# Final RMS norm tail: last token tile's mean moved to GpSimd, norm gains staged in PSUM for VectorE

A Trainium2 kernel in raw Bass, reviewed for correctness before it was run.

## The reference

~~~python
import math
import jax
import jax.numpy as jnp
from jax import lax
import numpy as np
D_MODEL = 1024
BATCH = 1
SEQ = 256
DEPTH = 1
N_ATTN_HEADS = 8
HEAD_DIM = 64
D_ATTN = N_ATTN_HEADS * HEAD_DIM
ROT_DIM = HEAD_DIM // 4
ROPE_THETA = 500000.0
MOBA_BLOCK = 256
MOBA_TOPK = 3
MOBA_Q_CHUNK = 32
N_SSM_HEADS = 16
SSM_HEAD_DIM = 64
D_SSM = N_SSM_HEADS * SSM_HEAD_DIM
SSM_GROUPS = 2
SSM_HEADS_PER_GROUP = N_SSM_HEADS // SSM_GROUPS
D_STATE = 128
CONV_K = 4
SSD_CHUNK = 256
D_CONV = D_SSM + 2 * SSM_GROUPS * D_STATE
DT_MIN = 0.001
DT_MAX = 0.1
D_MIX = D_ATTN + D_SSM
D_IN_PROJ = 3 * D_ATTN + D_SSM + D_CONV + N_SSM_HEADS
SPLIT_POINTS = (D_ATTN, 2 * D_ATTN, 3 * D_ATTN, 3 * D_ATTN + D_SSM, 3 * D_ATTN + D_SSM + D_CONV)
D_FF = 2816
FFN_RESIDUAL_WEIGHT = 0.5
EPS = 1e-6
kernel_name = "hymba_moba_ssd_macaron_layer"
def rms_norm(x, w):
    xf = x.astype(jnp.float32)
    y = xf * lax.rsqrt(jnp.mean(xf * xf, axis=-1, keepdims=True) + EPS)
    return (y * w.astype(jnp.float32)).astype(x.dtype)
def swiglu(h, w1, w3, w2):
    return (jax.nn.silu(h @ w1) * (h @ w3)) @ w2
def pad_seq(t, axis, multiple):
    pad = (-t.shape[axis]) % multiple
    widths = [(0, 0)] * t.ndim
    widths[axis] = (0, pad)
    return jnp.pad(t, widths)
def rotary_tables(seq_len):
    inv_freq = ROPE_THETA ** (-jnp.arange(0, ROT_DIM, 2, dtype=jnp.float32) / ROT_DIM)
    ang = jnp.arange(seq_len, dtype=jnp.float32)[:, None] * inv_freq[None, :]
    return jnp.cos(ang), jnp.sin(ang)
def partial_rotary(t, cos, sin):
    half = ROT_DIM // 2
    tf = t[..., :ROT_DIM].astype(jnp.float32)
    r1, r2 = tf[..., :half], tf[..., half:]
    rot = jnp.concatenate([r1 * cos - r2 * sin, r2 * cos + r1 * sin], axis=-1)
    return jnp.concatenate([rot.astype(t.dtype), t[..., ROT_DIM:]], axis=-1)
def moba_attention(q, k, v):
    Bn, Hn, S, Dh = q.shape
    q, k, v = (pad_seq(t, 2, MOBA_BLOCK) for t in (q, k, v))
    S_pad = q.shape[2]
    nb = S_pad // MOBA_BLOCK
    topk = min(MOBA_TOPK, nb)
    kb = k.reshape(Bn, Hn, nb, MOBA_BLOCK, Dh)
    vb = v.reshape(Bn, Hn, nb, MOBA_BLOCK, Dh)
    k_mean = jnp.mean(kb.astype(jnp.float32), axis=3)
    n_chunks = S_pad // MOBA_Q_CHUNK
    q_chunks = jnp.moveaxis(q.reshape(Bn, Hn, n_chunks, MOBA_Q_CHUNK, Dh), 2, 0)
    b_idx = jnp.arange(Bn)[:, None, None, None]
    h_idx = jnp.arange(Hn)[None, :, None, None]
    scale = Dh ** -0.5
    L = MOBA_BLOCK
    def one_chunk(args):
        q_c, c = args
        q_pos = c * MOBA_Q_CHUNK + jnp.arange(MOBA_Q_CHUNK)
        own = (c * MOBA_Q_CHUNK) // MOBA_BLOCK
        gate = jnp.einsum('bhqd,bhnd->bhqn', q_c.astype(jnp.float32), k_mean)
        fully_past = jnp.arange(nb) < own
        gate = jnp.where(fully_past, gate, -jnp.inf)
        top_val, top_idx = lax.top_k(gate, topk)
        valid = jnp.isfinite(top_val)
        k_sel = kb[b_idx, h_idx, top_idx]
        v_sel = vb[b_idx, h_idx, top_idx]
        s_sel = jnp.einsum('bhqd,bhqjld->bhqjl', q_c, k_sel).astype(jnp.float32) * scale
        s_sel = jnp.where(valid[..., None], s_sel, -jnp.inf).reshape(Bn, Hn, MOBA_Q_CHUNK, topk * L)
        k_own = lax.dynamic_index_in_dim(kb, own, axis=2, keepdims=False)
        v_own = lax.dynamic_index_in_dim(vb, own, axis=2, keepdims=False)
        s_own = jnp.einsum('bhqd,bhld->bhql', q_c, k_own).astype(jnp.float32) * scale
        k_pos = own * MOBA_BLOCK + jnp.arange(MOBA_BLOCK)
        s_own = jnp.where(k_pos[None, :] <= q_pos[:, None], s_own, -jnp.inf)
        p = jax.nn.softmax(jnp.concatenate([s_sel, s_own], axis=-1), axis=-1).astype(v.dtype)
        p_sel = p[..., :topk * L].reshape(Bn, Hn, MOBA_Q_CHUNK, topk, L)
        p_own = p[..., topk * L:]
        return (jnp.einsum('bhqjl,bhqjld->bhqd', p_sel, v_sel)
                + jnp.einsum('bhql,bhld->bhqd', p_own, v_own))
    out = lax.map(one_chunk, (q_chunks, jnp.arange(n_chunks)))
    out = jnp.moveaxis(out, 0, 2).reshape(Bn, Hn, S_pad, Dh)
    return out[:, :, :S]
def causal_depthwise_conv(u, w, b):
    C = u.shape[-1]
    y = lax.conv_general_dilated(u, w[:, None, :].astype(u.dtype), window_strides=(1,),
                                 padding=[(CONV_K - 1, 0)],
                                 dimension_numbers=('NWC', 'WIO', 'NWC'),
                                 feature_group_count=C)
    return y + b
def segsum(a):
    T = a.shape[-1]
    cs = jnp.cumsum(a, axis=-1)
    diff = cs[..., :, None] - cs[..., None, :]
    mask = jnp.tril(jnp.ones((T, T), dtype=bool))
    return jnp.where(mask, diff, -jnp.inf)
def ssd_mixer(z, xBC, dt_raw, conv_w, conv_b, dt_bias, A_log, D_skip, norm_w):
    Bn, S, _ = xBC.shape
    G, R, P, N, Lc = SSM_GROUPS, SSM_HEADS_PER_GROUP, SSM_HEAD_DIM, D_STATE, SSD_CHUNK
    xBC = jax.nn.silu(causal_depthwise_conv(xBC, conv_w, conv_b))
    xs, Bm, Cm = jnp.split(xBC, (D_SSM, D_SSM + G * N), axis=-1)
    dt = jax.nn.softplus(dt_raw.astype(jnp.float32) + dt_bias.astype(jnp.float32))
    A = -jnp.exp(A_log.astype(jnp.float32)).reshape(G, R)
    xs, Bm, Cm, dt = (pad_seq(t, 1, Lc) for t in (xs, Bm, Cm, dt))
    S_pad = xs.shape[1]
    nc = S_pad // Lc
    X = xs.reshape(Bn, nc, Lc, G, R, P)
    Bc = Bm.reshape(Bn, nc, Lc, G, N)
    Cc = Cm.reshape(Bn, nc, Lc, G, N)
    dtc = dt.reshape(Bn, nc, Lc, G, R)
    a = jnp.transpose(dtc * A, (0, 3, 4, 1, 2))
    a_cs = jnp.cumsum(a, axis=-1)
    Xdt = X * dtc[..., None]
    decay_in = jnp.exp(segsum(a))
    CB = jnp.einsum('bclgn,bcsgn->bgcls', Cc, Bc)
    y_diag = jnp.einsum('bgrcls,bcsgrp->bclgrp', CB[:, :, None] * decay_in, Xdt)
    decay_states = jnp.exp(a_cs[..., -1:] - a_cs)
    states = jnp.einsum('bclgn,bgrcl,bclgrp->bcgrpn', Bc, decay_states, Xdt)
    states = jnp.concatenate([jnp.zeros_like(states[:, :1]), states], axis=1)
    a_last = jnp.pad(a_cs[..., -1], ((0, 0), (0, 0), (0, 0), (1, 0)))
    decay_chunk = jnp.exp(segsum(a_last))
    states = jnp.einsum('bgrzc,bcgrpn->bzgrpn', decay_chunk, states)[:, :-1]
    y_off = jnp.einsum('bclgn,bcgrpn,bgrcl->bclgrp', Cc, states, jnp.exp(a_cs))
    y = y_diag + y_off + X * D_skip.astype(jnp.float32).reshape(G, R)[:, :, None]
    y = y.reshape(Bn, S_pad, D_SSM)[:, :S]
    y = y * jax.nn.silu(z.astype(jnp.float32))
    y = rms_norm(y.reshape(Bn, S, G, D_SSM // G), norm_w.reshape(G, D_SSM // G))
    return y.reshape(Bn, S, D_SSM).astype(z.dtype)
def setup_inputs(seed: int = 0) -> dict:
    key = jax.random.key(seed)
    ks = jax.random.split(key, 20)
    f32 = jnp.float32
    def normal(k, shape, scale):
        return jax.random.normal(k, shape, f32) * scale
    def gain(k, shape):
        return 1.0 + 0.02 * jax.random.normal(k, shape, f32)
    dt_init = jnp.exp(jax.random.uniform(ks[9], (DEPTH, N_SSM_HEADS), f32,
                                         math.log(DT_MIN), math.log(DT_MAX)))
    return {
        "x": normal(ks[0], (BATCH, SEQ, D_MODEL), 1.0),
        "ffn1_norm": gain(ks[1], (DEPTH, D_MODEL)),
        "ffn1_w1": normal(ks[2], (DEPTH, D_MODEL, D_FF), D_MODEL ** -0.5),
        "ffn1_w3": normal(ks[3], (DEPTH, D_MODEL, D_FF), D_MODEL ** -0.5),
        "ffn1_w2": normal(ks[4], (DEPTH, D_FF, D_MODEL), D_FF ** -0.5),
        "mix_norm": gain(ks[5], (DEPTH, D_MODEL)),
        "w_in": normal(ks[6], (DEPTH, D_MODEL, D_IN_PROJ), D_MODEL ** -0.5),
        "conv_w": normal(ks[7], (DEPTH, CONV_K, D_CONV), CONV_K ** -0.5),
        "conv_b": normal(ks[8], (DEPTH, D_CONV), 0.01),
        "dt_bias": dt_init + jnp.log(-jnp.expm1(-dt_init)),
        "A_log": jnp.log(jax.random.uniform(ks[10], (DEPTH, N_SSM_HEADS), f32, 1.0, 16.0)),
        "D_skip": 1.0 + 0.1 * jax.random.normal(ks[11], (DEPTH, N_SSM_HEADS), f32),
        "attn_out_norm": gain(ks[12], (DEPTH, D_ATTN)),
        "ssd_out_norm": gain(ks[13], (DEPTH, D_SSM)),
        "w_out": normal(ks[14], (DEPTH, D_MIX, D_MODEL), D_MIX ** -0.5),
        "ffn2_norm": gain(ks[15], (DEPTH, D_MODEL)),
        "ffn2_w1": normal(ks[16], (DEPTH, D_MODEL, D_FF), D_MODEL ** -0.5),
        "ffn2_w3": normal(ks[17], (DEPTH, D_MODEL, D_FF), D_MODEL ** -0.5),
        "ffn2_w2": normal(ks[18], (DEPTH, D_FF, D_MODEL), D_FF ** -0.5),
        "final_norm": gain(ks[19], (D_MODEL,)),
    }
def reference(x, ffn1_norm, ffn1_w1, ffn1_w3, ffn1_w2, mix_norm, w_in, conv_w, conv_b,
              dt_bias, A_log, D_skip, attn_out_norm, ssd_out_norm, w_out,
              ffn2_norm, ffn2_w1, ffn2_w3, ffn2_w2, final_norm):
    Bn, S, _ = x.shape
    cos, sin = rotary_tables(S)
    def heads(t):
        return t.reshape(Bn, S, N_ATTN_HEADS, HEAD_DIM).transpose(0, 2, 1, 3)
    for l in range(DEPTH):
        h = rms_norm(x, ffn1_norm[l])
        x = x + FFN_RESIDUAL_WEIGHT * swiglu(h, ffn1_w1[l], ffn1_w3[l], ffn1_w2[l])
        h = rms_norm(x, mix_norm[l])
        proj = h @ w_in[l]
        q, k, v, z, xBC, dt_raw = jnp.split(proj, SPLIT_POINTS, axis=-1)
        attn = moba_attention(partial_rotary(heads(q), cos, sin),
                              partial_rotary(heads(k), cos, sin), heads(v))
        attn = rms_norm(attn.transpose(0, 2, 1, 3).reshape(Bn, S, D_ATTN), attn_out_norm[l])
        ssd = ssd_mixer(z, xBC, dt_raw, conv_w[l], conv_b[l], dt_bias[l], A_log[l],
                        D_skip[l], ssd_out_norm[l])
        x = x + jnp.concatenate([attn, ssd], axis=-1) @ w_out[l]
        h = rms_norm(x, ffn2_norm[l])
        x = x + FFN_RESIDUAL_WEIGHT * swiglu(h, ffn2_w1[l], ffn2_w3[l], ffn2_w2[l])
    return rms_norm(x, final_norm)
_drawn_inputs = setup_inputs
def setup_inputs(seed=0):
    import zlib
    import numpy as np
    out = dict(_drawn_inputs(seed))
    spreads = {}
    factors = {'ffn1_norm': 4.797,
     'conv_b': 7.336,
     'attn_out_norm': 6.924,
     'ssd_out_norm': 4.88,
     'ffn2_norm': 8.0,
     'final_norm': 2.846}
    for name, (base, spread) in spreads.items():
        noise = np.random.default_rng([zlib.crc32(name.encode()), seed]).standard_normal(out[name].shape)
        drawn = base * np.exp(spread * noise) if base else spread * noise
        out[name] = jnp.asarray(drawn.astype(out[name].dtype))
    for name, factor in factors.items():
        out[name] = (out[name] * factor).astype(out[name].dtype)
    return out
~~~

## The kernel before

This version passed the check below.

Parts that the change does not touch are left out, as marked.

~~~python
from contextlib import ExitStack
import numpy as np
import concourse.bass as bass
from concourse import mybir
P = 128
SEQ, D, F = 256, 1024, 2816
TT = SEQ // P
KD = D // P
HEADS, HD, ROT = 8, 64, 16
D_ATTN = HEADS * HD
SH, SP_, GROUPS = 16, 64, 2
D_SSM = SH * SP_
N_STATE, TAPS = 128, 4
D_CONV = D_SSM + 2 * GROUPS * N_STATE
D_IN = 3 * D_ATTN + D_SSM + D_CONV + SH
D_MIX = D_ATTN + D_SSM
CT = D_CONV // P
EPS = 1e-6
THETA = 500000.0
MASKED = -(2.0 ** 99)
RAW_SLOTS, HALF_SLOTS = 3, 6
HALF = 1024
FT = F // P
FI = FT // 2
WIDE_FROM = 2
DOWN_ORDER = (1, 2, 4, 6, 5, 7, 3)
DOWN_PARTS = (4, 5, 5, 7)
PAIRS = FI - 1
LAST_PAIR = FI - 1
MIX_UNIT0 = 3 * FI
CONV_ORDER = (8, 9, 10, 11, 0, 1, 2, 3, 4, 5, 6, 7)
CHUNKS = ("z0", "q", "k", "z1", "v")
M_CHUNK = {"z0": 0, "q": 16, "k": 20, "z1": 24, "v": 28}
M_CONV, M_OUT = 4, 32
CHUNK_COL = {"q": 0, "k": D_ATTN, "v": 2 * D_ATTN, "z0": 3 * D_ATTN, "z1": 3 * D_ATTN + 512}
OUT_ROWS = (4, 5, 6, 7, 8, 9, 10, 11, 0, 1, 2, 3)
MIX_HALVES = 12 + 4 * len(CHUNKS) + 12
MIX_UNITS = MIX_HALVES // 2
MIX_HALF0 = 4 * FI
MIX_SLOT = (4, 3, 2, 5, 0, 1)
FFN_SLOT = ((0, 1, 3, 5), (0, 1, 2, 5))
SPLIT_LEFT, SPLIT_REST = 4, (2, 3)
# ... lines 43 to 46 left out
P_BANK = {1: 4, 2: 0, 3: 1, 4: 2, 5: 5, 6: 6, 7: 7}
GU_BANK = 3
C_ID, C_TRI, C_COS, C_SIN, C_SEL, C_AHEAD, C_END = 0, 128, 384, 416, 448, 464, 720
LEAST = -3.0e38
DT_ROWS = 3 * SH
# ... lines 52 to 67 left out
def build(nc, x_in, w1s, w3s, w2s, norms, w_in, conv_w, conv_b, dt_bias, A_log, D_skip,
          attn_norm, ssd_norm, w_out, consts, out):
    f32, f32r = mybir.dt.float32, mybir.dt.float32r
    ALU, ACT, AX = mybir.AluOpType, mybir.ActivationFunctionType, mybir.AxisListType
    with ExitStack() as ctx:
        def sb(name, shape, dtype=f32):
            return ctx.enter_context(nc.sbuf_tensor(name, shape, dtype))
        def sem(name):
            return ctx.enter_context(nc.semaphore(name))
# ... lines 77 to 86 left out
        ROW = 96
# ... lines 88 to 98 left out
        cs_heads = nc.dram_tensor("cs_heads", (SH, SEQ), f32, kind="Internal").ap()
# ... lines 100 to 104 left out
        with ExitStack() as ahead_of_kv:
            odd_hi = ahead_of_kv.enter_context(nc.sbuf_tensor("odd_hi", [P, 2, HALF], f32r))
# ... lines 107 to 110 left out
        with ExitStack() as mixer:
            xbc, qT, kT = (mixer.enter_context(nc.sbuf_tensor(name, shape, f32)) for name, shape in (
# ... lines 113 to 115 left out
        with ExitStack() as ahead_of_sums:
            odd_lo = ahead_of_sums.enter_context(nc.sbuf_tensor("odd_lo", [P, 2, HALF], f32r))
# ... lines 118 to 131 left out
        small = sb("small", [P, 2, SH])
        conv_p = sb("conv_p", [P, TAPS + 1, CT])
        wdt = sb("wdt", [P, KD, SH])
        wdt_parts = sb("wdt_parts", [P, KD, DT_ROWS], f32r)
        sumsq = sb("sumsq", [P, 2, 10])
        mean_sq = sb("mean_sq", [P, 10])
        rstd = sb("rstd", [P, 10])
        row_mean = sb("row_mean", [P, 4])
        minus_half = sb("minus_half", [P, 1])
        no_use = sb("no_use", [P, 1])
        eps = sb("eps", [P, 1])
        last_sq = sb("last_sq", [P, 1])
        bias_col = sb("bias_col", [DT_ROWS, 1])
        dtT = sb("dtT", [DT_ROWS, SEQ])
        bank = ctx.enter_context(nc.psum_tensor("bank", [P, 8, 512], f32))
        G_BANK, U_BANK = 4, 5
        PAIR_T_BANK = 6
        T_BANKS = (6, 7)
        ident, tri = cst[:, C_ID:C_ID + P], cst[:, C_TRI:C_TRI + SEQ]
        cos_t = cst[:, C_COS:C_COS + TT * ROT].rearrange("p (t r) -> p t r", t=TT)
        sin_t = cst[:, C_SIN:C_SIN + TT * ROT].rearrange("p (t r) -> p t r", t=TT)
        ahead = cst[:, C_AHEAD:C_AHEAD + SEQ]
        skip16, alog16 = (small[:, j, :] for j in range(2))
        x_loaded = [sem(f"x_loaded{j}") for j in range(2 * TT)]
        ident_loaded = sem("ident_loaded")
        rows_loaded = [[[sem(f"rows_loaded{odd}{kind}{low}") for low in range(2)] for kind in range(2)] for odd in range(2)]
        top_hi_ready = sem("top_hi_ready")
        top_ready = sem("top_ready")
        zeros_ready = sem("zeros_ready")
        ones_ready = sem("ones_ready")
        rows_cleared = sem("rows_cleared")
        norm_spread = sem("norm_spread")
        first_weighed = sem("first_weighed")
        consts_loaded = sem("consts_loaded")
        params_loaded = sem("params_loaded")
        mix_w_loaded = sem("mix_w_loaded")
        norm_loaded = [sem(f"norm_loaded{n}") for n in range(4)]
# ... lines 169 to 196 left out
        raw_odd_loaded = sem("raw_odd_loaded")
        sum_done = sem("sum_done")
        asum_done = sem("asum_done")
        left_hi_ready = sem("left_hi_ready")
        left_ready = sem("left_ready")
        corner_hi_ready = sem("corner_hi_ready")
        corner_ready = sem("corner_ready")
        sum4_hi_ready = sem("sum4_hi_ready")
        sum4_ready = sem("sum4_ready")
        sums_hi_ready = sem("sums_hi_ready")
        sums_ready = sem("sums_ready")
        asum_hi_ready = sem("asum_hi_ready")
        asum_ready = sem("asum_ready")
        last_hi_ready = sem("last_hi_ready")
        last_ready = sem("last_ready")
        pair_copied = sem("pair_copied")
        fold_copied = sem("fold_copied")
        fold_sum = sem("fold_sum")
        folded = sem("folded")
        upper_folded = sem("upper_folded")
        fourth_product = sem("fourth_product")
        halves_copied = sem("halves_copied")
        halves_added = sem("halves_added")
        silu_ready = sem("silu_ready")
        gu_ready = sem("gu_ready")
        gu_hi_ready = sem("gu_hi_ready")
        gu_split = sem("gu_split")
        pair_used = sem("pair_used")
        pair_done = sem("pair_done")
        pair_silu_ready = sem("pair_silu_ready")
        pair_gu_ready = sem("pair_gu_ready")
        pair_T = sem("pair_T")
        acc_ready = sem("acc_ready")
        dve_step = sem("dve_step")
        neg_a_ready = sem("neg_a_ready")
        conv_rows_T = sem("conv_rows_T")
        conv_p_ready = sem("conv_p_ready")
# ... lines 234 to 348 left out
        def _(sp):
            def load_x(t, c):
                cols = slice(c * 512, (c + 1) * 512)
                sp.dma_start(x[:, t, cols], x_in[t * P:(t + 1) * P, cols]).then_inc(x_loaded[2 * t + c], 16)
            load_x(0, 0)
            load_x(0, 1)
# ... lines 355 to 414 left out
            for t, c in ((0, 1), (0, 0), (1, 0)):
# ... lines 416 to 419 left out
                cols = slice(c * 512, (c + 1) * 512)
                sp.dma_start(out[t * P:(t + 1) * P, cols], normed[:, t, cols]).then_inc(out_stored, 16)
            sp.wait_ge(out_stored, 16 * 2 * TT)
        @block.gpsimd
        def _(pool):
            steps = [0]
            def step(ins):
                steps[0] += 1
                ins.then_inc(pool_step, 1)
                pool.wait_ge(pool_step, steps[0])
            pool.memset(cs_rows[:, :, :], 0.0).then_inc(zeros_ready, 1)
            pool.memset(ones_rows[0:ROW, :], 0.0).then_inc(ones_ready, 1)
            pool.wait_ge(zeros_ready, 1)
            pool.memset(ones_rows[ROW:ROW + 1, :], 1.0).then_inc(ones_ready, 1)
            pool.wait_ge(ones_ready, 2)
            pool.memset(eps[:, :], EPS).then_inc(eps_ready, 1)
            step(pool.memset(minus_half[:, :], -0.5))
            step(pool.memset(bias_col[:, :], 0.0))
            def mean_power(n, t):
                r = 2 * (n % 2) + t
                pool.wait_ge(mean_ready, 2 * n + t - 1)
                pool.tensor_tensor(rstd[:, r:r + 1], row_mean[:, r:r + 1], minus_half[:, :], ALU.pow).then_inc(rstd_ready, 1)
            def first_power(t):
                pool.wait_ge(left_mean_ready, t + 1)
                pool.tensor_tensor(rstd[:, t:t + 1], mean_sq[:, t:t + 1], minus_half[:, :], ALU.pow).then_inc(rstd_ready, 1)
            def weigh_first():
                left = slice(0, 512)
                pool.wait_ge(norm_loaded[3], 16)
                pool.wait_ge(x_ready, 9)
                pool.tensor_tensor(normed[:, 0, left], x[:, 0, left], norm_w[:, 1, left], ALU.mult).then_inc(out_weighed, 1)
            def mix_rstd(col, order):
                pool.wait_ge(sq_ready, order)
                m = mean_sq[:, col:col + 1]
                step(pool.tensor_scalar(m, sumsq[:, 0, col:col + 1], 1.0 / 512, EPS, ALU.mult, ALU.add))
                pool.tensor_tensor(rstd[:, col:col + 1], m, minus_half[:, :], ALU.pow).then_inc(rstd_ready, 1)
            def rotate(tok):
                v = tok[:, :, :].rearrange("p t (h d) -> p t h d", h=HEADS)
                for t in range(TT):
                    r = v[:, t, :, 0:ROT]
                    sn = sin_t[:, t, :].unsqueeze(1).to_broadcast([P, HEADS, ROT])
                    cs = cos_t[:, t, :].unsqueeze(1).to_broadcast([P, HEADS, ROT])
                    hr = ROT // 2
                    pool.tensor_tensor(rot_t[:, t, :, 0:hr], r[:, :, hr:ROT], sn[:, :, 0:hr], ALU.mult)
                    step(pool.tensor_tensor(rot_t[:, t, :, hr:ROT], r[:, :, 0:hr], sn[:, :, hr:ROT], ALU.mult))
# ... lines 464 to 481 left out
            def fold_first():
# ... lines 483 to 487 left out
                add(T4, 0, 0)
                pool.wait_ge(fold_sum, 1)
                pool.wait_ge(up_done, looped(0, LAST_PAIR, 1) + 1)
                add(T1, 1, 0)
                pool.wait_ge(fold_sum, 2)
                pool.wait_ge(gu_split, FT)
                add(T1, 1, 1)
            def fold(n):
                for j, (t, c, part) in enumerate(((0, 0, T4), (0, 1, T1), (1, 1, T3), (1, 0, T3))):
# ... lines 497 to 502 left out
                    if j in (1, 2):
                        pool.wait_ge(fold_sum, 4 * n + j)
                    xs = x[:, t, c * 512:(c + 1) * 512]
                    pool.tensor_tensor(xs, w2_sum[:, part, :], xs, ALU.add).then_inc(folded, 1)
            def params_loads():
# ... lines 508 to 513 left out
                pool.wait_ge(first_products, 4)
                pool.dma_start(norm_w[:, 1, :], norms[1].partition_broadcast(P)).then_inc(norm_loaded[1], 16)
                pool.wait_ge(first_products, 6)
                pool.dma_start(mix_w[:, 0:D_ATTN], attn_norm.partition_broadcast(P)).then_inc(mix_w_loaded, 16)
# ... lines 518 to 524 left out
            def cs_spread():
# ... lines 526 to 528 left out
                pool.wait_ge(transposed, 8)
                pool.wait_ge(sq_ready, sq_count(1, 1) + 2)
                pool.wait_ge(cs_stored, 16)
                for j, place in enumerate((norm_w[:, 0, :], norm_w[:, 1, :], normed[:, :, 0:512], z_silu[:, :, 512:1024])):
                    src = cs_heads[4 * j:4 * j + 4, :]
                    src = src.rearrange("a l -> (a l)") if j < 2 else src.rearrange("(t a) l -> t (a l)", t=TT)
                    pool.dma_start(place, src.partition_broadcast(P)).then_inc(cs_loaded[j], 16)
            pool.wait_ge(sq_ready, 2)
            pool.tensor_tensor(mean_sq[:, 0:1], sumsq[:, 0, 0:1], sumsq[:, 1, 0:1], ALU.add).then_inc(left_mean_ready, 1)
            first_power(0)
            pool.wait_ge(sq_ready, 3)
            step(pool.tensor_scalar(sumsq[:, 0, 1:2], sumsq[:, 0, 1:2], EPS, None, ALU.add))
            pool.wait_ge(sq_ready, 4)
            pool.tensor_tensor(mean_sq[:, 1:2], sumsq[:, 0, 1:2], sumsq[:, 1, 1:2], ALU.add).then_inc(left_mean_ready, 1)
            first_power(1)
            pool.wait_ge(first_products, 2)
# ... lines 545 to 554 left out
                    pool.tensor_tensor(
                        normed[:, t, D_ATTN + j * 512:D_ATTN + (j + 1) * 512].rearrange("p (h d) -> p h d", d=SP_),
                        x_tok[:, t, j * 512:(j + 1) * 512].rearrange("p (h d) -> p h d", d=SP_),
                        skip16[:, 8 * j:8 * j + 8].unsqueeze(2).to_broadcast([P, 8, SP_]), ALU.mult).then_inc(skip_ready, 1)
            pool.wait_ge(consts_loaded, 16)
            pool.wait_ge(proj_out, 4)
            rotate(q_tok)
            pool.wait_ge(proj_out, 6)
            rotate(k_tok)
            for j in range(2):
                pool.wait_ge(decay_ready, 4 * (j + 1))
                pool.dma_start(norm_w[:, j, :], norms[2 + j].partition_broadcast(P)).then_inc(norm_loaded[2 + j], 16)
            for col in range(4, 10):
                mix_rstd(col, col + 5)
            for t in range(TT):
                mean_power(2, t)
            fold(1)
            weigh_first()
            for t in range(TT):
                mean_power(3, t)
        @block.scalar
        def _(act):
            def split_hi(slot, src, loaded, count, columns):
                act.wait_ge(loaded, count)
                dst = w_hi[:, slot, :]
                act.activation(by_tile(dst) if columns else dst, src, ACT.Copy).then_inc(hi_ready, 1)
            def ffn_hi(n, i, odd, kind):
                _, slot, src = ffn_half(n, i, odd, kind)
                u0 = FFN_UNIT0[n] + kind
                split_hi(slot, src, raw_loaded[u0 % RAW_SLOTS], i * 16 + loads_count(u0), True)
            def rows_hi(odd, kind, low):
                act.wait_ge(rows_loaded[odd][kind][low], 16)
                act.activation(rows_part(w_hi[:, ffn_half(0, 0, odd, kind)[1], :], low), rows_src(odd, kind, low),
                               ACT.Copy).then_inc(hi_ready if low else top_hi_ready, 1)
            def first_scale(t):
                act.wait_ge(first_weighed, t + 1)
                act.wait_ge(rstd_ready, t + 1)
                left = normed[:, t, 0:512]
                act.activation(left, left, ACT.Identity, scale=rstd[:, t:t + 1]).then_inc(scaled_left, 1)
            def mix_hi(m):
                if m == 0:
# ... lines 596 to 612 left out
            def first_square(t, c):
                act.wait_ge(x_loaded[2 * t + c], 16)
                cols = slice(c * 512, (c + 1) * 512)
                act.activation(x_tok[:, t, cols], x[:, t, cols], ACT.Square, scale=D ** -0.5,
                               accum_out=sumsq[:, c, t:t + 1]).then_inc(sq_ready, 1)
            def square_x(n, t, c):
                square_part(n, t, c)
                if c == 0:
                    left_mean(n, t)
                else:
                    full_mean(n, t)
            def square_part(n, t, c):
                act.wait_ge(x_ready, 4 * (n - 1) + 2 * t + c + 1)
                cols, r = slice(c * 512, (c + 1) * 512), 2 * (n % 2) + t
                act.activation(z_silu[:, t, cols], x[:, t, cols], ACT.Square, scale=D ** -0.5,
                               accum_out=sumsq[:, c, r:r + 1]).then_inc(sq_ready, 1)
            def left_mean(n, t):
                r = 2 * (n % 2) + t
                act.wait_ge(eps_ready, 1)
                act.wait_ge(sq_ready, sq_count(n, t) + 1)
                act.activation(mean_sq[:, r:r + 1], sumsq[:, 0, r:r + 1], ACT.Identity,
                               bias=eps[:, :]).then_inc(left_mean_ready, 1)
            def full_mean(n, t):
                r = 2 * (n % 2) + t
                act.wait_ge(sq_ready, sq_count(n, t) + 2)
                act.wait_ge(left_mean_ready, 2 * n + t + 1)
                act.activation(row_mean[:, r:r + 1], sumsq[:, 1, r:r + 1], ACT.Identity,
                               bias=mean_sq[:, r:r + 1]).then_inc(mean_ready, 1)
            def square_last():
                for j in range(2):
                    act.wait_ge(x_ready, 12 + j)
                    cols = slice(512 + j * SEQ, 512 + (j + 1) * SEQ)
                    act.activation(z_silu[:, 1, cols], x[:, 1, cols], ACT.Square, scale=D ** -0.5,
                                   accum_out=last_sq[:, :] if j else sumsq[:, 1, 3:4]).then_inc(sq_ready, 1)
                    act.wait_ge(sq_ready, sq_count(3, 1) + 2 + j)
                    if j == 0:
                        act.wait_ge(left_mean_ready, 8)
                        act.activation(mean_sq[:, 3:4], sumsq[:, 1, 3:4], ACT.Identity,
                                       bias=mean_sq[:, 3:4]).then_inc(left_mean_ready, 1)
                    else:
                        act.wait_ge(left_mean_ready, 9)
                        act.activation(row_mean[:, 3:4], last_sq[:, :], ACT.Identity,
                                       bias=mean_sq[:, 3:4]).then_inc(mean_ready, 1)
            def scale_out():
                act.wait_ge(out_weighed, 1)
                act.wait_ge(rstd_ready, rstd_count(3) + 1)
                left = normed[:, 0, 0:512]
                act.activation(left, left, ACT.Identity, scale=rstd[:, 2:3]).then_inc(first_out, 1)
            def scale_right(n, t):
                act.wait_ge(weighed, weighed_count(n, t))
                act.wait_ge(rstd_ready, rstd_count(n) + t + 1)
                r, right = 2 * (n % 2) + t, normed[:, t, 512:1024]
                act.activation(right, right, ACT.Identity, scale=rstd[:, r:r + 1]).then_inc(
                    last_out if (n, t) == (3, 1) else scaled_right, 1)
            def hT_hi_part(count, bank_n, row, t):
                act.wait_ge(transposed, count)
                act.activation(hT_hi[:, row:row + 4, t * P:(t + 1) * P],
                               bank[:, bank_n, :].rearrange("p (k c) -> p k c", k=4), ACT.Copy).then_inc(hT_hi_ready, 1)
            def norm_hi(n, t):
                for j in range(2):
                    hT_hi_part(hT_count(n) + 2 * t + j + 1, T_BANKS[j], 4 * j, t)
            def left_hi(n, i, odd):
# ... lines 675 to 678 left out
                act.activation(in_two(w_hi[:, SPLIT_LEFT, :]), w2_blocks(n, odd)[:, 0:3:2, :],
                               ACT.Copy).then_inc(left_hi_ready, 1)
            def sum4_hi(n, i):
                p = PAIRS * n + i
                act.wait_ge(sum_done, p * 3 + 3)
                if not (isinstance(p, int) and p == 0):
                    act.wait_ge(first_products, p)
                act.activation(w_hi[:, SPLIT_REST[n], 0:512], w2_sum[:, T4, :], ACT.Copy).then_inc(sum4_hi_ready, 1)
            def sums_hi_part(n, i):
                p = PAIRS * n + i
                if not (isinstance(p, int) and p == 0):
                    act.wait_ge(second_products, p)
                act.wait_ge(sum_done, p * 3 + 2)
                act.activation(sums_hi[:, :, :], w2_sum[:, 0:3, :], ACT.Copy).then_inc(sums_hi_ready, 1)
            def corner_hi(n, i, odd):
                p = PAIRS * n + i
                w2_wait(act, n, i, odd)
                if not (isinstance(p, int) and p == 0):
                    act.wait_ge(second_products, p)
                act.activation(w_hi[:, SPLIT_REST[n], 512:1024], w2_blocks(n, odd)[:, 3, :], ACT.Copy).then_inc(corner_hi_ready, 1)
            def asum_hi_part(n, i):
                p = PAIRS * n + i
                if not (isinstance(p, int) and p == 0):
                    act.wait_ge(second_products, p)
                act.wait_ge(asum_done, p * 4 + 4)
                act.activation(asum_hi[:, :, :], asum, ACT.Copy).then_inc(asum_hi_ready, 1)
            def second_hi(n, i, odd):
                sums_hi_part(n, i)
                corner_hi(n, i, odd)
                asum_hi_part(n, i)
            def last_hi(n, j):
                w2_wait(act, n, FI - 1, 0)
                act.activation(in_two(w_hi[:, FFN_SLOT[n][j], :]), w2_blocks(n, 0)[:, 2 * j:2 * j + 2, :],
                               ACT.Copy).then_inc(last_hi_ready, 1)
            def fold_copy(n):
                act.wait_ge(first_products, PAIRS * (n + 1))
                act.wait_ge(sum4_ready, PAIRS * (n + 1))
                act.activation(w2_sum[:, T4, :], bank[:, P_BANK[1], :], ACT.Copy, scale=0.5).then_inc(fold_copied, 1)
            def silu(n, i, odd):
                f = looped(n, i, odd)
                act.wait_ge(up_done, f + 1)
                act.activation(silu_g, bank[:, GU_BANK, 0:SEQ], ACT.Silu).then_inc(silu_ready, 1)
            def copy_halves(n, i, odd, kind):
# ... lines 722 to 727 left out
                act.activation(halves[:, kind, :, :].rearrange("p j l -> p (j l)"), bank[:, GU_BANK, :],
                               ACT.Copy).then_inc(halves_copied, 1)
            def silu_sum(n, i, odd):
                act.wait_ge(halves_added, wide_tile(n, i, odd) + 1)
                act.activation(silu_g, silu_g, ACT.Silu).then_inc(silu_ready, 1)
            def product_hi(n, i, odd, cols=SEQ):
                if odd == 0:
                    act.wait_ge(first_products, PAIRS * n + i)
                act.wait_ge(gu_ready, looped(n, i, odd) + 1)
                if n == 0 and odd and is_last(i):
                    act.wait_ge(last_products, 2)
                act.activation(gu_parts(n, i, odd)[0][:, 0:cols], gu[:, odd, 0:cols], ACT.Copy).then_inc(gu_hi_ready, 1)
            def ffn_step(n, i, parity):
                copy_halves(n, i, 0, 0)
# ... lines 742 to 935 left out
            def probsT_out(h):
                act.wait_ge(probsT_done, h + 1)
                act.activation(probsT[:, h, :], bank[:, probs_bank(h), 0:384], ACT.Copy).then_inc(probsT_ready, 1)
            for t in range(TT):
                chunk_out("z0", t, ACT.Silu, z_silu[:, :, 0:512])
# ... lines 941 to 943 left out
            act.wait_ge(dtT_done, 1)
            act.activation(dtT[:, :], bank[0:DT_ROWS, 7, 0:SEQ], ACT.Identity, bias=bias_col[:, :]).then_inc(dtT_ready, 1)
            for m in range(5, MIX_HALVES):
                if m < 17:
# ... lines 948 to 973 left out
                if m == 13:
                    for g in range(GROUPS):
                        act.wait_ge(cb_done, g + 1)
                        act.activation(cb[:, g, :], bank[:, 4 + g, 0:384], ACT.Copy).then_inc(cb_ready, 1)
                if m == 17:
                    x_tok_out(0)
# ... lines 980 to 1015 left out
                if m == 40:
                    for kind in range(2):
                        act.wait_ge(half_used, 39 + kind)
                        ffn_hi(1, 0, 0, kind)
            for kind in range(2):
                act.wait_ge(pv_done, HEADS)
                act.activation(by_tile(odd_hi[:, kind, :]), odd_src(kind), ACT.Copy).then_inc(hi_ready, 1)
            square_x(2, 0, 0)
            square_x(2, 0, 1)
            scale_right(2, 0)
            norm_hi(2, 0)
            square_x(2, 1, 0)
            square_x(2, 1, 1)
            scale_right(2, 1)
            act.wait_ge(half_used, 41)
            ffn_hi(1, 1, 0, 0)
            norm_hi(2, 1)
            ffn_steps(1)
            for c in range(2):
                square_x(3, 0, c)
            square_x(3, 1, 0)
            square_last()
            scale_out()
            scale_right(3, 1)
            act.wait_ge(last_out, 1)
            act.dma_start(out[P:2 * P, 512:1024], normed[:, 1, 512:1024]).then_inc(out_stored, 16)
        @block.vector
        def _(dve):
            steps = [0]
            def step(ins):
                steps[0] += 1
                ins.then_inc(dve_step, 1)
                dve.wait_ge(dve_step, steps[0])
            def split_lo(half, columns):
                h, slot, src = half
                dve.wait_ge(hi_ready, h + 1)
                hi, lo = w_hi[:, slot, :].bitcast(f32), w_lo[:, slot, :]
                if columns:
                    hi, lo = by_tile(hi), by_tile(lo)
# ... lines 1055 to 1063 left out
            def update_x(n, t, c):
                dve.wait_ge(acc_ready, 4 * (n - 1) + 2 * t + c + 1)
                if n == 1:
                    if t:
                        dve.wait_ge(fold_sum, 3 + c)
                    elif c:
                        dve.wait_ge(upper_folded, 2)
                    else:
                        dve.wait_ge(folded, 1)
                if n == 3:
                    if c:
                        dve.wait_ge(fold_sum, 7 + t)
                    else:
                        dve.wait_ge(folded, 3 * t + 4)
                xs = x[:, t, c * 512:(c + 1) * 512]
                dve.scalar_tensor_tensor(xs, bank[:, 2 * t + c, :], 1.0 if n == 2 else 0.5, xs,
                                         ALU.mult, ALU.add).then_inc(x_ready, 1)
            def update_last():
                dve.wait_ge(fold_sum, 8)
                for j in range(2):
                    dve.wait_ge(acc_ready, 12 + j)
                    cols = slice(512 + j * SEQ, 512 + (j + 1) * SEQ)
                    xs = x[:, 1, cols]
                    dve.scalar_tensor_tensor(xs, bank[:, P_BANK[1] if j else 3, 0:SEQ], 0.5, xs, ALU.mult, ALU.add).then_inc(x_ready, 1)
            def scale_both(n, t):
                norm_half(n, t, 0).then_inc(scaled_left, 1)
                norm_half(n, t, 1).then_inc(scaled_right, 1)
            def first_weigh(t):
                dve.wait_ge(norm_spread, 1)
                left = slice(0, 512)
                dve.tensor_tensor(normed[:, t, left], x[:, t, left], bank[:, 2, :], ALU.mult).then_inc(first_weighed, 1)
            def rows_lo(odd, kind, low):
                slot, order = ffn_half(0, 0, odd, kind)[1], 2 * odd + kind + 1
                dve.wait_ge(hi_ready if low else top_hi_ready, order)
                return dve.tensor_tensor(rows_part(w_lo[:, slot, :], low), rows_src(odd, kind, low),
                                         rows_part(w_hi[:, slot, :].bitcast(f32), low), ALU.subtract)
            def weigh_x(n, t, c):
                if t == 0:
                    dve.wait_ge(norm_loaded[n], 16)
                dve.wait_ge(x_ready, 4 * (n - 1) + 2 * t + c + 1 + (n + t + c == 5))
                cols = slice(c * 512, (c + 1) * 512)
                dve.tensor_tensor(normed[:, t, cols], x[:, t, cols], norm_w[:, n % 2, cols], ALU.mult).then_inc(weighed, 1)
            def scale_left(n, t):
                dve.wait_ge(weighed, weighed_count(n, t) - 1)
                dve.wait_ge(rstd_ready, rstd_count(n) + t + 1)
                r, left = 2 * (n % 2) + t, normed[:, t, 0:512]
                dve.tensor_scalar(left, left, rstd[:, r:r + 1], None, ALU.mult).then_inc(scaled_left, 1)
            def norm_half(n, t, c):
                if t == 0:
                    dve.wait_ge(norm_loaded[n], 16)
                dve.wait_ge(rstd_ready, rstd_count(n) + t + 1)
                r, cols = 2 * (n % 2) + t, slice(c * 512, (c + 1) * 512)
                return dve.scalar_tensor_tensor(normed[:, t, cols], x[:, t, cols], rstd[:, r:r + 1], norm_w[:, n % 2, cols],
                                                ALU.mult, ALU.mult)
            def hT_lo_part(count, bank_n, row, t):
                dve.wait_ge(hT_hi_ready, count)
                part = slice(t * P, (t + 1) * P)
                dve.tensor_tensor(hT_lo[:, row:row + 4, part],
                                  bank[:, bank_n, :].rearrange("p (k c) -> p k c", k=4),
                                  hT_hi[:, row:row + 4, part].bitcast(f32), ALU.subtract).then_inc(hT_ready, 1)
            def norm_lo(n, t):
                for j in range(2):
                    hT_lo_part(hT_count(n) + 2 * t + j + 1, T_BANKS[j], 4 * j, t)
            def pair_sums(n, i, odd):
                left_sums(n, i, odd)
                middle_sum(n, i, odd)
            def left_sums(n, i, odd):
                p, w = PAIRS * n + i, w2_blocks(n, odd)
                w2_wait(dve, n, i, odd)
                if not (isinstance(p, int) and p == 0):
                    dve.wait_ge(sums_ready, p)
                dve.tensor_tensor(w2_sum[:, T1:T3 + 1, :], w[:, 1:4:2, :], w[:, 0:2, :], ALU.subtract).then_inc(sum_done, 1)
            def middle_sum(n, i, odd):
# ... lines 1137 to 1159 left out
            def operand_sum(n, i, k):
# ... lines 1161 to 1170 left out
                else:
                    dve.wait_ge(asum_done, p * 4 + order)
                dve.tensor_tensor(asum[:, k, :], left, right, op).then_inc(asum_done, 1)
            def left_lo(n, i, odd):
                dve.wait_ge(left_hi_ready, PAIRS * n + i + 1)
# ... lines 1176 to 1201 left out
            def fold_sums(n):
# ... lines 1203 to 1205 left out
                dve.scalar_tensor_tensor(w2_sum[:, T1, :], bank[:, P_BANK[6], :], 0.5, w2_sum[:, T4, :],
                                         ALU.mult, ALU.add).then_inc(fold_sum, 1)
                dve.wait_ge(fold_sum, 4 * n + 1)
                dve.wait_ge(last_products, 3 * n + 3)
                dve.scalar_tensor_tensor(w2_sum[:, T3, :], bank[:, P_BANK[7], :], 0.5, w2_sum[:, T1, :],
                                         ALU.mult, ALU.add).then_inc(fold_sum, 1)
            def fold_first():
                def add(j, t, c, done):
# ... lines 1214 to 1218 left out
                dve.scalar_tensor_tensor(w2_sum[:, T1, :], bank[:, P_BANK[6], :], 0.5, w2_sum[:, T4, :],
                                         ALU.mult, ALU.add).then_inc(fold_sum, 1)
                dve.wait_ge(last_products, 2)
                add(5, 0, 1, upper_folded)
# ... lines 1223 to 1480 left out
            def ssd_gate(g):
                cols = slice(D_ATTN + 512 * g, D_ATTN + 512 * (g + 1))
                for t in range(TT):
                    dve.wait_ge(y_added, 2 * g + t + 1)
                    dve.wait_ge(proj_out, 8 if g else 2)
                    dve.tensor_tensor(normed[:, t, cols], normed[:, t, cols], z_silu[:, t, 512 * g:512 * (g + 1)],
                                      ALU.mult).then_inc(gated, 1)
            def mix_scale(col, cols, count):
                dve.wait_ge(mix_w_loaded, 32)
                for t in range(TT):
                    dve.wait_ge(rstd_ready, count + t + 1)
                    dve.scalar_tensor_tensor(normed[:, t, cols], normed[:, t, cols], rstd[:, col + t:col + t + 1],
                                             mix_w[:, cols], ALU.mult, ALU.mult).then_inc(scaled, 1)
            def score_max(h):
                dve.wait_ge(scores_done, h + 1)
# ... lines 1496 to 1500 left out
                step(dve.tensor_tensor_reduce(kept[:, 128:384], s[:, 128:384], ahead[:, :], 1.0, LEAST,
                                              ALU.add, ALU.max, row_max[:, h, 1:2]))
                dve.tensor_scalar(row_bias[:, h, :], row_max[:, h, :], -(HD ** -0.5), None, ALU.mult).then_inc(max_ready, 1)
            def attention_out():
                dve.wait_ge(probs_ready, 2 * HEADS)
# ... lines 1506 to 1571 left out
            update_x(2, 0, 1)
            weigh_x(2, 0, 1)
            scale_left(2, 0)
            odd_split_lo(1)
            norm_lo(2, 0)
            update_x(2, 1, 0)
            update_x(2, 1, 1)
            weigh_x(2, 1, 0)
            weigh_x(2, 1, 1)
            scale_left(2, 1)
            norm_lo(2, 1)
            ffn_steps(1)
            fold_right(1, 0)
            update_x(3, 0, 0)
            update_x(3, 0, 1)
            fold_right(1, 1)
            update_x(3, 1, 0)
            update_last()
            dve.wait_ge(norm_loaded[3], 16)
            weigh_x(3, 1, 1)
            norm_half(3, 0, 1).then_inc(scaled_right, 1)
            norm_half(3, 1, 0).then_inc(scaled_left, 1)
        @block.tensor
        def _(pe):
            def three(dst, lhs, rhs, start, stop):
                pe.matmul(dst, lhs[0], rhs[0], start=start, stop=False, skip_group_check=True)
                pe.matmul(dst, lhs[0], rhs[1], start=False, stop=False, skip_group_check=True)
                return pe.matmul(dst, lhs[1], rhs[0], start=False, stop=stop, skip_group_check=True)
            def hT(k, part):
                return hT_hi[:, k, part], hT_lo[:, k, part]
            def w_cols(slot, k):
                return tuple(w[:, slot, k * P:(k + 1) * P] for w in (w_hi, w_lo))
            def tok(t):
                return slice(t * P, (t + 1) * P)
            def columns_product(slot, dst, part=slice(0, SEQ), tiles=range(KD)):
                for k in tiles:
                    last = three(dst[:, part], w_cols(slot, k), hT(k, part), k == 0, k == KD - 1)
                return last
# ... lines 1610 to 2094 left out
_INS = ["x", "ffn1_norm", "ffn1_w1", "ffn1_w3", "ffn1_w2", "mix_norm", "w_in", "conv_w", "conv_b",
        "dt_bias", "A_log", "D_skip", "attn_out_norm", "ssd_out_norm", "w_out",
        "ffn2_norm", "ffn2_w1", "ffn2_w3", "ffn2_w2", "final_norm"]
def kernel(**inputs):
# ... lines 2099 to 2102 left out
    for name in _INS + ["shape_constants"]:
# ... lines 2104 to 2110 left out
        t[name] = nc.dram_tensor(f"in_{name}", a.shape, mybir.dt.from_np(a.dtype), kind="ExternalInput").ap()
    out = nc.dram_tensor("out_x", (SEQ, D), mybir.dt.float32, kind="ExternalOutput").ap()
# ... lines 2113 to 2119 left out
~~~

## The change

The change shortens the end of the kernel, where the last token tile passes through the final RMS norm. GpSimd now adds up the partial sums of squares and takes the power itself in `last_power`, which replaces a chain of small ScalarE activations. ScalarE copies the final gains into PSUM banks 6 and 7 once those banks have been folded. VectorE's last multiplies then take one SBUF tensor and one PSUM tensor, so they no longer compete with GpSimd for the shared SBUF read port.

~~~diff
--- before.py
+++ after.py
@@ -146,8 +146,9 @@
         bank = ctx.enter_context(nc.psum_tensor("bank", [P, 8, 512], f32))
         G_BANK, U_BANK = 4, 5
         PAIR_T_BANK = 6
         T_BANKS = (6, 7)
+        NORM_BANKS = (6, 7)
         ident, tri = cst[:, C_ID:C_ID + P], cst[:, C_TRI:C_TRI + SEQ]
         cos_t = cst[:, C_COS:C_COS + TT * ROT].rearrange("p (t r) -> p t r", t=TT)
         sin_t = cst[:, C_SIN:C_SIN + TT * ROT].rearrange("p (t r) -> p t r", t=TT)
         ahead = cst[:, C_AHEAD:C_AHEAD + SEQ]
@@ -211,8 +212,9 @@
         last_ready = sem("last_ready")
         pair_copied = sem("pair_copied")
         fold_copied = sem("fold_copied")
         fold_sum = sem("fold_sum")
+        norm_copied = sem("norm_copied")
         folded = sem("folded")
         upper_folded = sem("upper_folded")
         fourth_product = sem("fourth_product")
         halves_copied = sem("halves_copied")
@@ -441,8 +443,16 @@
                 pool.tensor_tensor(rstd[:, r:r + 1], row_mean[:, r:r + 1], minus_half[:, :], ALU.pow).then_inc(rstd_ready, 1)
             def first_power(t):
                 pool.wait_ge(left_mean_ready, t + 1)
                 pool.tensor_tensor(rstd[:, t:t + 1], mean_sq[:, t:t + 1], minus_half[:, :], ALU.pow).then_inc(rstd_ready, 1)
+            def last_power():
+                mean, parts = mean_sq[:, 3:4], (sumsq[:, 1, 3:4], last_sq[:, :])
+                pool.wait_ge(sq_ready, sq_count(3, 1) + 1)
+                step(pool.tensor_scalar(mean, sumsq[:, 0, 3:4], EPS, None, ALU.add))
+                for j in range(2):
+                    pool.wait_ge(sq_ready, sq_count(3, 1) + 2 + j)
+                    step(pool.tensor_tensor(mean, mean, parts[j], ALU.add))
+                pool.tensor_tensor(rstd[:, 3:4], mean, minus_half[:, :], ALU.pow).then_inc(rstd_ready, 1)
             def weigh_first():
                 left = slice(0, 512)
                 pool.wait_ge(norm_loaded[3], 16)
                 pool.wait_ge(x_ready, 9)
@@ -569,10 +579,10 @@
             for t in range(TT):
                 mean_power(2, t)
             fold(1)
             weigh_first()
-            for t in range(TT):
-                mean_power(3, t)
+            mean_power(3, 0)
+            last_power()
         @block.scalar
         def _(act):
             def split_hi(slot, src, loaded, count, columns):
                 act.wait_ge(loaded, count)
@@ -643,17 +653,14 @@
                     act.wait_ge(x_ready, 12 + j)
                     cols = slice(512 + j * SEQ, 512 + (j + 1) * SEQ)
                     act.activation(z_silu[:, 1, cols], x[:, 1, cols], ACT.Square, scale=D ** -0.5,
                                    accum_out=last_sq[:, :] if j else sumsq[:, 1, 3:4]).then_inc(sq_ready, 1)
-                    act.wait_ge(sq_ready, sq_count(3, 1) + 2 + j)
-                    if j == 0:
-                        act.wait_ge(left_mean_ready, 8)
-                        act.activation(mean_sq[:, 3:4], sumsq[:, 1, 3:4], ACT.Identity,
-                                       bias=mean_sq[:, 3:4]).then_inc(left_mean_ready, 1)
-                    else:
-                        act.wait_ge(left_mean_ready, 9)
-                        act.activation(row_mean[:, 3:4], last_sq[:, :], ACT.Identity,
-                                       bias=mean_sq[:, 3:4]).then_inc(mean_ready, 1)
+            def norm_copy():
+                act.wait_ge(norm_loaded[3], 16)
+                act.wait_ge(fold_sum, 6)
+                for c in range(2):
+                    act.activation(bank[:, NORM_BANKS[c], :], norm_w[:, 1, c * 512:(c + 1) * 512],
+                                   ACT.Copy).then_inc(norm_copied, 1)
             def scale_out():
                 act.wait_ge(out_weighed, 1)
                 act.wait_ge(rstd_ready, rstd_count(3) + 1)
                 left = normed[:, 0, 0:512]
@@ -1030,11 +1037,12 @@
             act.wait_ge(half_used, 41)
             ffn_hi(1, 1, 0, 0)
             norm_hi(2, 1)
             ffn_steps(1)
+            norm_copy()
             for c in range(2):
                 square_x(3, 0, c)
-            square_x(3, 1, 0)
+            square_part(3, 1, 0)
             square_last()
             scale_out()
             scale_right(3, 1)
             act.wait_ge(last_out, 1)
@@ -1112,10 +1120,17 @@
                 if t == 0:
                     dve.wait_ge(norm_loaded[n], 16)
                 dve.wait_ge(rstd_ready, rstd_count(n) + t + 1)
                 r, cols = 2 * (n % 2) + t, slice(c * 512, (c + 1) * 512)
-                return dve.scalar_tensor_tensor(normed[:, t, cols], x[:, t, cols], rstd[:, r:r + 1], norm_w[:, n % 2, cols],
+                weights = bank[:, NORM_BANKS[c], :] if n == 3 else norm_w[:, n % 2, cols]
+                return dve.scalar_tensor_tensor(normed[:, t, cols], x[:, t, cols], rstd[:, r:r + 1], weights,
                                                 ALU.mult, ALU.mult)
+            def weigh_last():
+                dve.wait_ge(norm_copied, 2)
+                dve.wait_ge(x_ready, 14)
+                right = slice(512, 1024)
+                dve.tensor_tensor(normed[:, 1, right], x[:, 1, right], bank[:, NORM_BANKS[1], :],
+                                  ALU.mult).then_inc(weighed, 1)
             def hT_lo_part(count, bank_n, row, t):
                 dve.wait_ge(hT_hi_ready, count)
                 part = slice(t * P, (t + 1) * P)
                 dve.tensor_tensor(hT_lo[:, row:row + 4, part],
@@ -1586,10 +1601,9 @@
             update_x(3, 0, 1)
             fold_right(1, 1)
             update_x(3, 1, 0)
             update_last()
-            dve.wait_ge(norm_loaded[3], 16)
-            weigh_x(3, 1, 1)
+            weigh_last()
             norm_half(3, 0, 1).then_inc(scaled_right, 1)
             norm_half(3, 1, 0).then_inc(scaled_left, 1)
         @block.tensor
         def _(pe):
~~~

## The check

The check is the build for the chip, then a run in the instruction-level simulator with its race detector on. The run must end, and the outputs must be finite and agree with the reference within bounds. The ways it can end:

A. it passes
B. a data race: two accesses to the same memory (SBUF, PSUM or DRAM) that nothing orders, a PSUM bank conflict among them
C. a semaphore race: a wait that different increments can meet, or an increment or clear that is not ordered with a wait and can change what the wait sees
D. deadlock or hang: instructions wait on each other for ever, whether the build finds the cycle, the simulator stops, or the run times out
E. NaN or inf turns up in an output or on the way
F. wrong values: finite, but they differ from the reference by more than the check allows
G. a read of memory that was never written or still holds another tile's data, or an access out of bounds
H. the build refuses the kernel: no space, an operand or instruction that the hardware rules do not allow, or a check of the builder such as low-precision accumulation
I. the chip stops the program with an error

## The review, before the run

**`x_ready` against the new wait (least trusted).** `weigh_last` has `dve.wait_ge(x_ready, 14)`. The increments shown come from VectorE:
- `update_x(1, ...)` runs over four blocks and gives 1 to 4. The waits `4 * (n - 1) + 2 * t + c + 1` in `square_part` agree with this.
- `update_x(2, ...)` gives 5 to 8.
- `update_x(3, 0, 0)`, `(3, 0, 1)` and `(3, 1, 0)` give 9, 10 and 11. `weigh_first` waits for 9, which is consistent.
- `update_last` loops `for j in range(2)` and gives 12 and 13.

The total is 13. Two other lines confirm it. `square_last` waits `x_ready, 12 + j`, so 12 and 13 for the same two halves. The replaced call `weigh_x(3, 1, 1)` waited for 8 + 2 + 1 + 1 + (3+1+1 == 5) = 13.

A hidden extra increment before `update_last` would have let `square_last` read a half too early in the version that passed. After `update_last`, the VectorE program holds only `weigh_last` and two `norm_half` calls, and none of them touches `x_ready`. The ends of the ScalarE and GpSimd programs are shown, and neither increments it. Nothing supplies a fourteenth increment.

**What stops.** VectorE blocks in `weigh_last`, so the last `weighed`, `scaled_right` and `scaled_left` increments never come. ScalarE passes `scale_out` but blocks in `scale_right(3, 1)` on `weighed_count(3, 1)`. Its final store is never issued, so SP cannot reach `out_stored` of `16 * 2 * TT`. GpSimd finishes, but it increments nothing that VectorE awaits.

**Banks 6 and 7.** `norm_copy` waits `fold_sum, 6`. With four increments per FFN, 5 is VectorE's read of `P_BANK[6]` and 6 is its read of `P_BANK[7]`, the latter after `last_products`. The updates that follow read banks 0, 1, 2, 3 and 4, and by the fold arithmetic `fold_right` should read bank 5. The final norm needs no transposes. Hidden PE code could still write these banks late, for instance through `PAIR_T_BANK`, but that bank, 6, must hold P6 until the fold, which likely places the pair path early. The Trainium skill's PSUM page demands ordering by bank and quadrant. `fold_sum` gives it before the copy, and `norm_copied, 2` gives it before the VectorE reads.

**Could `norm_copy` itself block?** It follows `ffn_steps(1)` on ScalarE. `fold_sum` 6 needs only work from inside the FFN steps. `norm_loaded[3]` is a GpSimd DMA issued much earlier. Safe.

**`norm_half` for n = 3.** The calls `(3, 0, 1)` and `(3, 1, 0)` come after `weigh_last`, so both banks would be written. `NORM_BANKS[c]` matches the column half. `weigh_first` still reads `norm_w` in SBUF, which stays intact.

**`last_power`.** It waits `sq_count(3, 1) + 1`, `+ 2` and `+ 3`, matching `square_part(3, 1, 0)` and the two activations of `square_last`. Each accumulation goes through `step`, which waits for completion before `mean` is read again. EPS is added once and the scale `D ** -0.5` is in the squares, so the mean is right. `mean_sq[:, 3:4]` was last used for n = 1, ordered through `mean_ready`.

**Other counts.** `mean_ready` now ends at 5, which `mean_power(3, 0)` needs. `left_mean_ready` ends at 7, which `full_mean(3, 0)` needs. `rstd_ready` keeps one increment per tile.

**Operand rules and numerics.** VectorE takes only one PSUM tensor input in each new instruction, all fp32. The ScalarE write to PSUM is fp32. GpSimd touches only SBUF. A Copy of fp32 gains changes no value that matters.

The arithmetic and bank reuse hold up; the threshold 14 does not.

Chances: A 2%, B 2%, C 1%, D 92%, E 0.5%, F 1%, G 0.5%, H 0.5%, I 0.5%.

Forecast: D

## The result

The version deadlocked.

~~~text
DeadlockException: Deadlock detected!
simulate(): machine quiescent with 6 timeline(s) still parked — deadlock:
  core 0 I-1478: parked on SemWait { wait: SyncWait { sync_type: semaphore, id: 145, ant_name: Some("weighed"), wait_mode: sem_ge_imm, wait_value: Some(7), wait_reg: None }, receive_overhead_ns: 4 }
  core 0 I-252: parked on SemWait { wait: SyncWait { sync_type: semaphore, id: 147, ant_name: Some("scaled_right"), wait_mode: sem_ge_imm, wait_value: Some(7), wait_reg: None }, receive_overhead_ns: 0 }
  core 0 I-2593: parked on SemWait { wait: SyncWait { sync_type: semaphore, id: 135, ant_name: Some("x_ready"), wait_mode: sem_ge_imm, wait_value: Some(14), wait_reg: None }, receive_overhead_ns: 7 }
  core 0 I-2595: parked on DeviceAcquire { device: Engine { engine: DVE, component: WAIT_STAGE }, role: OTHER, parts: DeviceParts { mask: 65535, mode: 0 } }
  core 0 I-4760: parked on SemWait { wait: SyncWait { sync_type: semaphore, id: 97, ant_name: Some("barrier_Pool_Activation_PE_DVE_SP_release"), wait_mode: sem_ge_imm, wait_value: Some(1), wait_reg: None }, receive_overhead_ns: 12 }
  core 0 I-4766: parked on SemWait { wait: SyncWait { sync_type: semaphore, id: 96, ant_name: Some("barrier_Pool_Activation_PE_DVE_SP_gather"), wait_mode: sem_ge_imm, wait_value: Some(4), wait_reg: None }, receive_overhead_ns: 8 }
  The program has branches, so an instruction said to be still to come may never run.
  Core 0: DVE is stuck at I-2593 (TensorTensor, kernel.py:1131): x_ready (Sem135) is 13 and must be >= 14. Everything found on this core that adds to it has run; DVE I-2590 (TensorScalarPtr, kernel.py:1095) is the last in program order.
  Core 0: SP is stuck at I-252 (DMACopy, kernel.py:423): scaled_right (Sem147) is 6 and must be >= 7. DVE I-2596 (TensorScalarPtr, kernel.py:1125) would add 1, but comes 2 instructions after I-2593, where DVE is stuck.
  Core 0: PL is stuck at I-4766 (EventSemaphore, just after kernel.py:454): barrier_Pool_Activation_PE_DVE_SP_gather (Sem96) is 1 and must be >= 4. SP I-4763 (Drain, just after kernel.py:423) would add 1, but comes 4 instructions after I-252, where SP is stuck; 2 more instructions would add to it.
  Core 0: PE is stuck at I-4760 (EventSemaphore, just after kernel.py:1613): barrier_Pool_Activation_PE_DVE_SP_release (Sem97) is 0 and must be >= 1. PL I-4767 (EventSemaphore) would add 4, but comes 1 instruction after I-4766, where PL is stuck.
[cut]
~~~

## The repair

A later version passed the same check. Against the failing version:

~~~diff
--- before.py
+++ after.py
@@ -1120,19 +1120,19 @@
                 if t == 0:
                     dve.wait_ge(norm_loaded[n], 16)
                 dve.wait_ge(rstd_ready, rstd_count(n) + t + 1)
                 r, cols = 2 * (n % 2) + t, slice(c * 512, (c + 1) * 512)
                 weights = bank[:, NORM_BANKS[c], :] if n == 3 else norm_w[:, n % 2, cols]
                 return dve.scalar_tensor_tensor(normed[:, t, cols], x[:, t, cols], rstd[:, r:r + 1], weights,
                                                 ALU.mult, ALU.mult)
             def weigh_last():
                 dve.wait_ge(norm_copied, 2)
-                dve.wait_ge(x_ready, 14)
+                dve.wait_ge(x_ready, 13)
                 right = slice(512, 1024)
                 dve.tensor_tensor(normed[:, 1, right], x[:, 1, right], bank[:, NORM_BANKS[1], :],
                                   ALU.mult).then_inc(weighed, 1)
             def hT_lo_part(count, bank_n, row, t):
                 dve.wait_ge(hT_hi_ready, count)
                 part = slice(t * P, (t + 1) * P)
                 dve.tensor_tensor(hT_lo[:, row:row + 4, part],
                                   bank[:, bank_n, :].rearrange("p (k c) -> p k c", k=4),
                                   hT_hi[:, row:row + 4, part].bitcast(f32), ALU.subtract).then_inc(hT_ready, 1)
~~~

## Why

**The fault.** `weigh_last` contains `dve.wait_ge(x_ready, 14)`, but the program increments `x_ready` only 13 times.

**The count.**
- `update_x` adds one per call. The calls for n = 1 and n = 2 cover four blocks each and bring the count to 8, as the index `4 * (n - 1) + 2 * t + c + 1` in the older waits implies.
- `update_x(3, 0, 0)`, `update_x(3, 0, 1)` and `update_x(3, 1, 0)` bring it to 9, 10 and 11.
- `update_last` splits the last block in two with `for j in range(2)`, which gives 12 and 13.

The tool confirms this: "x_ready (Sem135) is 13 and must be >= 14. Everything found on this core that adds to it has run". It names DVE I-2590 at kernel.py:1095 as the last adder in program order.

The replaced call already had the right number. `weigh_x(3, 1, 1)` computed 8 + 2 + 1 + 1 = 12, plus `(n + t + c == 5)` for the split block, which is 13. The new function turned that expression into a literal one too high.

**How the stop spreads.** No ring of engines is involved. One wait can never be met, and the others stand behind it.
- VectorE's order is `update_last()`, `weigh_last()`, `norm_half(3, 0, 1)`, `norm_half(3, 1, 0)`. It parks at I-2593, the `tensor_tensor` in `weigh_last`. Its one `weighed` increment and the `scaled_right` and `scaled_left` increments after it never happen.
- A wait for `weighed` to reach 7 is parked at I-1478. `scale_right(3, 1)` is the ScalarE call that fits. ScalarE's later wait on `last_out` and its own store come after it.
- SP is parked at a DMACopy that needs `scaled_right` at 7. The adder is DVE I-2596, two instructions after I-2593.
- GpSimd (PL) has left its own code and waits at a closing barrier for the other engines. TensorE (PE) waits for that barrier's release.

**The repair.** The only changed line is `dve.wait_ge(x_ready, 13)`. It is a cure and does not merely quiet the check. The value 13 is the increment of the second trip of `update_last`, the last write into `x[:, 1, 512:1024]`. `weigh_last` reads all of that range, so a threshold of 12 would cover only its first half.

The wait itself is still wanted although writer and reader are both on VectorE. The Trainium skill's page "VectorE: DVE Perf Modes" says that program order on that engine does not by itself make a read directly after a write safe, and that a semaphore between the two removes the hazard.

The rest of the change stayed as it was, and the repaired version passed. So the gains staged in banks 6 and 7, the `fold_sum` and `norm_copied` waits, `last_power` and the smaller `mean_ready` and `left_mean_ready` totals had no part in this failure.

**Not settled.** The tool output is cut, so its sentence for ScalarE is not printed. That I-1478 is `scale_right(3, 1)` rests on the semaphore and the code. A wait at 12 was not run.

## On a chip

The chip would hang too, since nothing in the program can bring `x_ready` to 14 and VectorE's remaining instructions stand behind that wait. This rests on the code and on the Trainium skill's page "Debugging Trainium Hangs", which lists unsatisfiable semaphore waits among the causes of kernel hangs; it was not run on a chip.

## The review in hindsight

The forecast was right. The deciding step was to count every increment up to `update_last` and then check the total of 13 in two independent ways: against `act.wait_ge(x_ready, 12 + j)` in `square_last`, and against the number that the replaced `weigh_x(3, 1, 1)` produced. It also closed the escape of an increment in lines left out, by arguing that an extra one before `update_last` would have let `square_last` read too early in the version that passed, and by finding none in the program ends shown after it.

One detail is loose. The review says SP "cannot reach `out_stored` of `16 * 2 * TT`". That is true, but SP stops earlier, at one of its own stores, which waits for the `scaled_right` increment from the `norm_half` call behind `weigh_last`. The review had listed that increment as missing without connecting it to SP.

## What to carry to other kernels

When a computed wait threshold is replaced by a literal, evaluate the old expression for the same arguments and compare the two numbers. Then count the semaphore's increments to the end of the program: a threshold above the total parks the engine for ever, and every engine that needs its later increments parks behind it. Where a block is split and adds two increments instead of one, check the number against another wait on the same semaphore.
